# A change to a kernel

A Trainium2 kernel in raw Bass. Each change is traced through the code before it is run; then its result is given, and at the end why.

## The inputs

From the reference program:

~~~python
D_MODEL = 2048
BATCH = 1
SEQ = 256
DEPTH = 1
DEC_BATCH = 8
DEC_SEQ = 8
PAST_LEN = 2048
PAGE_SIZE = 128
N_META = 16
MIX_WIDTH = D_MODEL
GLA_WIDTH = MIX_WIDTH // 2
GLA_HEADS = 4
GLA_DV = GLA_WIDTH // GLA_HEADS
GLA_DK = GLA_DV // 2
GLA_KEY_WIDTH = GLA_HEADS * GLA_DK
GLA_RANK = 16
GLA_GATE_NORM = 16.0
GLA_CHUNK = 64
S5_WIDTH = MIX_WIDTH - GLA_WIDTH
S5_GROUP = 16
S5_GROUPS = S5_WIDTH // S5_GROUP
S5_STATE = 64
N_GROUPS = 4
EXPERTS_PER_GROUP = 8
N_EXPERTS = N_GROUPS * EXPERTS_PER_GROUP
EXPERT_HIDDEN = D_MODEL // 4
TOP_K = 2
EXPERT_BLOCK = 128
EPS = 1e-6
IN_COLS = 2 * GLA_KEY_WIDTH + 2 * GLA_WIDTH + GLA_RANK + S5_WIDTH
kernel_name = 'hymba_gla_s5_hmoe_step'
~~~

The reference program's inputs, by name, type and shape:

~~~text
x_prompt: float32 [1, 256, 2048]
x_sample: float32 [8, 8, 2048]
state_gla: float32 [1, 8, 4, 128, 256]
state_s5_re: float32 [1, 8, 64, 64]
state_s5_im: float32 [1, 8, 64, 64]
meta: float32 [16, 2048]
g_mix: float32 [1, 2048]
w_in: float32 [1, 2048, 4112]
w_gk2: float32 [1, 16, 512]
b_gk: float32 [1, 512]
g_gla: float32 [1, 4, 256]
lam_re: float32 [1, 64, 64]
lam_im: float32 [1, 64, 64]
log_dt: float32 [1, 64]
s5_b_re: float32 [1, 64, 64, 16]
s5_b_im: float32 [1, 64, 64, 16]
s5_c_re: float32 [1, 64, 16, 64]
s5_c_im: float32 [1, 64, 16, 64]
d_skip: float32 [1, 64, 16]
w_glu: float32 [1, 1024, 1024]
b_glu: float32 [1, 1024]
w_out: float32 [1, 2048, 2048]
g_ffn: float32 [1, 2048]
w_rg: float32 [1, 2048, 4]
b_rg: float32 [1, 4]
w_re: float32 [1, 4, 2048, 8]
b_re: float32 [1, 4, 8]
w_gate: float32 [1, 32, 2048, 512]
w_up: float32 [1, 32, 2048, 512]
w_down: float32 [1, 32, 512, 2048]
g_final: float32 [2048]
~~~

## The kernel

This version passes the check below. Parts that the changes do not touch are left out, as marked.

~~~python
import math
from contextlib import ExitStack
import concourse.bass as bass
from concourse import mybir
F32 = mybir.dt.float32
I32 = mybir.dt.int32
U32 = mybir.dt.uint32
BF16 = mybir.dt.bfloat16
ALU = mybir.AluOpType
ACT = mybir.ActivationFunctionType
AX = mybir.AxisListType
D = 2048
# ... lines 13 to 17 left out
TO = SEQ + NS
XT_ROWS = T // 3
XW = 256
H, DK, DV = 4, 128, 256
# ... lines 22 to 24 left out
LC = 4
NCK, NPC, NCO, MC = T // LC, NPRE // LC, TO // LC, N_META // LC
NB = NJ // 4
CL = 32
NCP = (NPRE + CL - 1) // CL
PADT = NCP * CL - NPRE
NCS = NS // CL
NCH = NCP + NCS
SPC = CL // DSEQ
NG, EPG, NE, HID = 4, 8, 32, 512
CAP = 32
EPR = 4
SLOTS = EPR * CAP
NA = 2 * TO
NOVF = (NA - 1) // (CAP + 1)
NROUND = NE // EPR
# ... lines 41 to 43 left out
EPS = 1e-6
# ... lines 45 to 50 left out
NO_ROW = 4096
ARENA = 53188
TILES = ([("u", c) for c in range(8)] + [("a", 0)] + [("q", h) for h in range(4)] + [("k", h) for h in range(4)]
         + [("v", m) for m in range(8)] + [("r", m) for m in range(2)] + [("gk", h) for h in range(4)]
         + [("r", m) for m in range(2, 8)] + [("glu", c) for c in range(8)])
TIDX = {t: i for i, t in enumerate(TILES)}
# ... lines 57 to 74 left out
    def sync(self):
        if self.n:
            self.eng.wait_ge(self.sem, self.n)
class Region:
    def __init__(self, arena, start, size):
        self.arena, self.at, self.end = arena, start, start + size
# ... lines 81 to 94 left out
def build(nc, A):
    ctx = ExitStack()
    with ctx:
        def sem(name):
            return ctx.enter_context(nc.semaphore(name))
        arena = ctx.enter_context(nc.sbuf_tensor("arena", [128, ARENA], F32))
        ps = ctx.enter_context(nc.psum_tensor("ps", [128, 8, 512], F32))
        SIZE_A, SIZE_B, SIZE_C, SIZE_D = 24576, 8192, 5120, 12288
# ... lines 103 to 122 left out
        rT = ra.take(8, TO)
# ... lines 124 to 141 left out
        o_all = Region(arena, at_u, 2688).take(NCH - 1, DV)
# ... lines 143 to 146 left out
        Psel = r.take(3, SLOTS)
# ... lines 148 to 151 left out
        fold, slotL = r.take(128), r.take(128)
# ... lines 153 to 156 left out
        xcol, wrow, wq, rowf, rowc = r.take(1), r.take(1), r.take(1), r.take(1), r.take(1)
# ... lines 158 to 162 left out
        GUs = r.take(HID)
        Hs = r.take(4, CAP)
        HT = r.take(4, CAP)
# ... lines 166 to 168 left out
        mixT = Region(arena, at_c, SIZE_C).take(16, TO)
# ... lines 170 to 173 left out
        row_scale, tok = r.take(128), r.take(3, 2)
# ... lines 175 to 196 left out
        S = r.take(H, DV)
# ... lines 198 to 218 left out
        ident = r.take(128)
# ... lines 220 to 254 left out
        ssum = r.take(16)
# ... lines 256 to 331 left out
        st_added = sem("st_added")
        o_sqrt = sem("o_sqrt")
        o_rstd = sem("o_rstd")
        o_scaled = sem("o_scaled")
        o_turned = sem("o_turned")
        mix_gla = sem("mix_gla")
# ... lines 338 to 360 left out
        weights_used = sem("weights_used")
# ... lines 362 to 368 left out
        gu_copied = sem("gu_copied")
        gu_turned = sem("gu_turned")
        silu_ready = sem("silu_ready")
        hid_ready = sem("hid_ready")
# ... lines 373 to 378 left out
        last_added = sem("last_added")
# ... lines 380 to 382 left out
        fin_ss = [sem(f"fin_ss{t}") for t in range(3)]
        fin_rstd = [sem(f"fin_rstd{t}") for t in range(3)]
# ... lines 385 to 388 left out
        wq_ready = sem("wq_ready")
        rowf_ready = sem("rowf_ready")
# ... lines 391 to 398 left out
        XB = (2, 3, 5, 6)
        OB = ((0, 1, 4), (5, 6, 4))
        FB = (5, 7)
        TR = [128, 128, 64]
# ... lines 403 to 408 left out
        def st_count(c):
            return 2 * min(c, NCP) + 2 * SPC * max(c - NCP, 0)
# ... lines 411 to 415 left out
        def gate_up(i):
            return ps[:, 1, 256 * (i % 2):256 * (i % 2) + 256].rearrange("p (k x t) -> p k x t", k=4, x=2)
# ... lines 418 to 421 left out
        def _(sp):
# ... lines 423 to 426 left out
            def load_chunk(n):
                kind, i = CHUNKS[n]
                if n >= 2:
# ... lines 430 to 432 left out
                    else:
                        sp.wait_ge(proj_done, TIDX[(k0, 2 * i0 + 1)] + 1)
                if kind == "glu":
                    src, dst = w_glu[:, :, 256 * i:256 * i + 256], ring[n % 2][:, 0:2048]
                elif kind == "out":
                    src, dst = w_out[:, :, 256 * i:256 * i + 256], ring[n % 2]
                else:
                    c0 = COL0[kind] + 256 * i
                    src, dst = w_in[:, :, c0:c0 + 256], ring[n % 2]
# ... lines 442 to 446 left out
                sp.dma_start(dst.rearrange("p (k n) -> p k n", n=256), src).then_inc(ring_loaded[n % 2], 16)
# ... lines 448 to 479 left out
            for n in range(2, CIDX[("out", 2)]):
# ... lines 481 to 486 left out
                if n == CIDX[("glu", 2)]:
                    sp.wait_ge(proj_done, TIDX[("glu", 0)])
# ... lines 489 to 491 left out
            def expert_weights(e, first, pieces, fine=False):
                step = 1 if fine else 2
                for j in pieces[::step]:
                    if j < 8:
                        name, at = ("w_gate", "w_up")[j // 2 % 2], 2 * (j // 4) + j % 2
                        src, used = A[name][0].rearrange("e (p k) n -> e p (k n)", k=KT), 4 * (j // 4) + 2 * (j % 2) + 2
                    else:
                        src, at, used = A["w_down"][0].rearrange("e (p k) n -> e p (k n)", k=4), j - 8, j + 1
                    if not fine:
                        used += 2 if j < 8 else 1
                    if first is not None:
                        sp.wait_ge(weights_used, 12 * first + (used - 12))
# ... lines 504 to 506 left out
            sp.wait_ge(st_added, 2 * st_count(NCH))
# ... lines 508 to 511 left out
            def store_rows(c):
                cols = slice(256 * c, 256 * c + 256)
                sp.wait_ge(h_added, 3 * c + 2)
                sp.dma_start(hn_rows[0:SEQ, cols].rearrange("(t p) d -> p t d", p=128), hrow[:, 0:2, cols]).then_inc(hn_stored, 16)
                sp.wait_ge(h_added, 3 * c + 3)
                sp.dma_start(hn_rows[SEQ:TO, cols], hrow[0:NS, 2, cols]).then_inc(hn_stored, 16)
            for i in range(2, 8):
                load_chunk(CIDX[("out", i)])
                if i == 2:
                    sp.wait_ge(mix_gla, 2 * (NCH - 1))
# ... lines 522 to 570 left out
            for t in range(3):
                sp.wait_ge(fin_ready, t + 1)
                sp.dma_start(outs[t], hn[0:TR[t], t, :]).then_inc(y_stored, 16)
            sp.wait_ge(y_scattered, 32)
        @block.gpsimd
        def _(pool):
# ... lines 577 to 585 left out
            keep(ident, [[1, 128]], 0, -1).then_inc(ident_made, 1)
# ... lines 587 to 698 left out
            def cols(tab, a, b):
# ... lines 700 to 752 left out
            for r_, name in enumerate(("re", "im")):
                pool.dma_start(A[f"new_s5_{name}_prompt"].rearrange("l b (j g) p -> (l b j) (g p)", g=2),
                               hlT[0:NJ, 3 * r_, :]).then_inc(stores, 16)
                dst = A[f"new_s5_{name}_sample"].rearrange("l b (j g) p -> (l b j) (g p)", g=2)
                for m in range(2):
                    pool.dma_start(dst[128 * m:128 * m + 128, :], hlT[:, 3 * r_ + 1 + m, :]).then_inc(stores, 16)
            pool.wait_ge(st_added, 2 * st_count(NCH))
# ... lines 760 to 812 left out
            for x in range(4):
                pool.dma_start(gfinX[CAP * x:CAP * x + CAP], A["g_final"][512 * x:512 * x + 512]
                               .rearrange("(a d) -> a d", a=1).broadcast_to([CAP, 512])).then_inc(gains_loaded, 16)
# ... lines 816 to 841 left out
        def _(act):
# ... lines 843 to 849 left out
            def load_table(func):
                st.sync()
                st(sc.activation(warm, ident[0:1, 0:1], func))
# ... lines 853 to 865 left out
            def root(t):
                act.wait_ge(xn_rstd, 2 * t + 1)
                sc.activation(xss[0:XT_ROWS, t:t + 1], xss[0:XT_ROWS, t:t + 1], ACT.Sqrt).then_inc(xn_sqrt, 1)
# ... lines 869 to 916 left out
            def read_y(c):
                act.wait_ge(h_used, c + 1)
                for q in range(4):
                    for i in range(LC):
                        at = zT[32 * q:32 * q + 32, c, i:TO:LC]
                        y = sc.activation(at, ps[32 * i:32 * i + 32, YB[c % 2], NCO * q:NCO * q + NCO], ACT.Copy)
                y.then_inc(y_read, 1)
            def evacuate(p):
# ... lines 925 to 937 left out
                elif kind in "qkv":
# ... lines 939 to 944 left out
                    if kind == "v":
                        h_, dst = i // 2, vT[:, i % 2].rearrange("p c (h i) -> p c h i", i=CL)
                    else:
                        h_, dst = i, kT
# ... lines 949 to 958 left out
                elif kind == "r":
                    sc.activation(rT[:, i, :], src[:, 0:TO], ACT.Silu).then_inc(proj_read, 1)
# ... lines 961 to 964 left out
            def gates():
                act.wait_ge(rotated, 2 * NB)
                act.wait_ge(proj_read, TIDX[("gk", 3)] + 1)
# ... lines 968 to 981 left out
            def copy_v(c):
                act.wait_ge(front_done, c + 1)
                if c >= 2:
                    act.wait_ge(st_done, st_count(c - 1))
                sc.activation(Vn[c % 2], ps[:, 4, 0:DV], ACT.Copy).then_inc(v_copied, 1)
            def read_o(c):
                if c >= 1:
                    act.wait_ge(o_done, c)
                    st(sc.activation(junk, ps[:, 6, 0:DV], ACT.Square, accum_out=gss[:, c - 1:c]))
                    sc.activation(o_all[:, c - 1, :], ps[:, 6, 0:DV], ACT.Copy).then_inc(o_read, 1)
            def scale_o(chunks):
                for c in chunks:
                    sc.activation(o_all[:, c, :], o_all[:, c, :], ACT.Copy, scale=gss[:, 16 + c:17 + c]).then_inc(o_scaled, 1)
            for p in range(len(TILES)):
# ... lines 996 to 1018 left out
                if TILES[p] == ("glu", 5):
                    act.wait_ge(o_sqrt, 1)
                    sc.activation(gss[:, 0:NCH - 1], gss[:, 0:NCH - 1], ACT.Sqrt).then_inc(o_sqrt, 1)
# ... lines 1022 to 1037 left out
            for i in range(8):
                for t in range(3):
# ... lines 1040 to 1042 left out
                    sc.activation(hjunk[0:TR[t]], hrow[0:TR[t], t, 256 * i:256 * i + 256], ACT.Square,
                                  accum_out=ssp[0:TR[t], t, i:i + 1]).then_inc(h_ss, 1)
# ... lines 1045 to 1050 left out
            sc.activation(hss[:, 0:3], hss[:, 0:3], ACT.Sqrt).then_inc(h_rstd, 1)
# ... lines 1052 to 1055 left out
            for i in range(2):
                act.wait_ge(ex_in, i + 1)
                x_ = (x4.rearrange("p t g -> p (t g)"), x1.rearrange("p t g -> p (t g)"))[i]
                sc.activation(x_, x_, ACT.Exp).then_inc(ex_out, 1)
            def expert(m, i, inputs, last=False, ending=False):
                n = EPR * m + i
                if isinstance(n, int) and n == 0:
                    act.wait_ge(small_done, 1)
                act.wait_ge(gu_turned, n + 1)
                sc.activation(Hs, gate_up(i)[:, :, 0, :], ACT.Silu).then_inc(silu_ready, 1)
                if last:
                    return
                first = isinstance(m, int) and m == 0
                if first and i == 0:
                    return
                act.wait_ge(weights_used, 12 * (n + 1))
                if ending:
                    sc.activation(Os3[0:64], ps[0:64, 6, :], ACT.Copy).then_inc(out_a, 2)
                    return
                if not first:
                    act.wait_ge(sc_done, 6 * m)
                for i_ in (0, 1) if first and i == 1 else (i,):
                    for x in range(2):
                        sc.activation(Os[CAP * i_:CAP * i_ + CAP, 512 * x:512 * x + 512],
                                      ps[CAP * x:CAP * x + CAP, 6 + i_ % 2, :], ACT.Copy).then_inc(out_a, 1)
# ... lines 1081 to 1093 left out
            with act.Fori(1, NROUND - 1) as m:
                expert(m, 0, None)
                expert(m, 1, None)
                expert(m, 2, None)
                expert(m, 3, m + 1)
            with act.If(n_over > 0):
                with act.Fori(0, NOP) as o:
                    expert(o + (NROUND - 1), 0, o + (NROUND - 1))
                    for i in range(1, EPR):
                        expert(o + (NROUND - 1), i, None)
                act.nop()
            def token_root(t):
                act.wait_ge(last_added, 2 * (t + 1))
                sc.activation(hn[0:TR[t], t, :], hrow[0:TR[t], t, :], ACT.Square, accum_out=ssum[0:TR[t], 8 + t:9 + t])\
                  .then_inc(fin_rstd[t], 1)
                act.wait_ge(fin_ss[t], 1)
                sc.activation(ssum[0:TR[t], 8 + t:9 + t], ssum[0:TR[t], 8 + t:9 + t], ACT.Sqrt).then_inc(fin_rstd[t], 1)
            m_last = n_over + (NROUND - 1)
            expert(m_last, 0, m_last)
            copy_gains((0, 1, 2, 3))
            expert(m_last, 1, None)
            expert(m_last, 2, None, False, True)
            load_table(ACT.Sqrt)
# ... lines 1117 to 1126 stand in the diff
            act.wait_ge(yq_root, 1)
            sc.activation(ssq[:, 1:2], ssq[:, 1:2], ACT.Sqrt).then_inc(yq_root, 1)
        @block.vector
        def _(dve):
            ve = nc.vector
            st = Steps(dve, dve_steps)
            def mean(t):
                v = xss[0:XT_ROWS, t:t + 1]
                dve.wait_ge(xn_sq, t + 1)
                ve.tensor_scalar(v, v, 1.0 / D, EPS, ALU.mult, ALU.add).then_inc(xn_rstd, 1)
# ... lines 1137 to 1139 left out
            def part(n):
                t, g = n // 4, n % 4
                dve.wait_ge(xn_turned, n + 1)
                ve.tensor_tensor(xnT[:, 4 * g:4 * g + 4, XT_ROWS * t:XT_ROWS * t + XT_ROWS],
                                 ps[:, XB[n % 4], 0:4 * XT_ROWS].rearrange("p (k t) -> p k t", k=4),
# ... lines 1145 to 1235 left out
            def kernel_blocks(c):
# ... lines 1237 to 1250 left out
                for i in range(1, 3):
                    for i_ in range(i):
                        at = 32 * (3 - i + i_)
# ... lines 1254 to 1324 left out
            dve.wait_ge(proj_read, TIDX[("gk", 3)] + 1)
# ... lines 1326 to 1352 left out
            ve.tensor_tensor(bp, bc(lastp, 2, CL), bp, ALU.subtract).then_inc(gate_b, 1)
# ... lines 1354 to 1359 left out
            def front(c):
# ... lines 1361 to 1365 left out
                if c >= 1:
                    dve.wait_ge(st_done, st_count(c))
# ... lines 1368 to 1379 left out
            def add_states(c, which=None):
                sample = c >= NCP
                for s_ in which or range(SPC if sample else 1):
                    dve.wait_ge(st_done, st_count(c) + (4 * (s_ // 2) + 3 + s_ % 2 if sample else 2))
                    for h_ in range(H):
                        b_, at = state_bank(c, s_, h_)
                        if sample:
                            dst = sstate[c - NCP][:, s_, h_]
                            dcol = eb[:, c, h_, DSEQ * s_ + DSEQ - 1:DSEQ * s_ + DSEQ]
                        else:
                            dst, dcol = S[:, h_], eb[:, c, h_, CL - 1:CL]
                        if c == 0 and h_ == 0:
                            dve.wait_ge(masks_made, 3)
                        if h_ == 0 and c >= 1:
                            dve.wait_ge(st_added, 2 * st_count(c))
                        ve.scalar_tensor_tensor(out=dst, in0=dst, scalar=dcol, in1=ps[:, b_, at:at + DV], op0=ALU.mult,
                                                op1=ALU.add).then_inc(st_added, 1)
            def gate_s5(c):
                dve.wait_ge(proj_read, TIDX[("glu", c)] + 1)
                dve.wait_ge(z_ready, 1)
                ve.tensor_tensor(mixT[:, 8 + c, :], glu_t[c % 2], zT[:, c, :], ALU.mult).then_inc(mix_s5, 1)
            for c in range(NCH - 1):
# ... lines 1402 to 1404 left out
                if kind == "glu":
                    gate_s5(i)
                    m = slice(2 * i, 2 * i + 2)
                    st(ve.tensor_tensor(rT[:, m], rT[:, m], bc(ggla[:, m].unsqueeze(2), 2, TO), ALU.mult))
            front(NCH - 1)
            add_states(NCH - 1, range(2))
            dve.wait_ge(o_read, NCH - 1)
            g10 = gss[:, 0:NCH - 1]
            ve.tensor_scalar(g10, g10, 1.0 / DV, EPS, ALU.mult, ALU.add).then_inc(o_sqrt, 1)
            gate_s5(4)
# ... lines 1415 to 1430 stand in the diff
                    dve.wait_ge(wout_done, 3 * i + t + 1)
                    if t < 2:
                        d_ = hrow[:, t, 256 * i:256 * i + 256]
                        ve.tensor_tensor(d_, d_, ps[:, OB[i % 2][t], 0:256], ALU.add).then_inc(h_added, 1)
                    else:
# ... lines 1436 to 1442 left out
            for t in range(3):
                st(ve.tensor_reduce(hss[0:TR[t], t:t + 1], ssp[0:TR[t], t, :], AX.X, ALU.add))
            st.sync()
            ve.tensor_scalar(hss[:, 0:3], hss[:, 0:3], 1.0 / D, EPS, ALU.mult, ALU.add).then_inc(h_rstd, 1)
# ... lines 1447 to 1449 left out
            ve.reciprocal(tok[:, :, 1], hss[:, 0:3]).then_inc(h_rstd, 1)
# ... lines 1451 to 1523 left out
            ve.tensor_scalar(rowid, ps[:, 1, 0:1], -1.0, float(NO_ROW), ALU.mult, ALU.add).then_inc(row_known, 1)
# ... lines 1525 to 1562 left out
            def spread_copies():
                for i, dst in enumerate((slotB, ewtB)):
                    dve.wait_ge(spread_done, i + 1)
                    ve.tensor_copy(dst, ps[:, 4 + 2 * i:6 + 2 * i, 0:TO]).then_inc(spread_copied, 1)
            def way_back(m, column=slotp):
# ... lines 1568 to 1572 left out
                else:
                    dve.wait_ge(whalf, m)
                    ve.tensor_scalar(slotp, slotp, float(SLOTS), None, ALU.add).then_inc(wstep, 1)
# ... lines 1576 to 1582 left out
            def add_part(m, i, last=False):
                t, j = i // 2, i % 2
                b_ = 4 - 2 * j
                dve.wait_ge(sc_done, 6 * m + i + (7 if last else 1))
                d_ = hrow[0:TR[t], t, 1024 * j:1024 * j + 1024]
                ve.tensor_tensor(d_, d_, ps[0:TR[t], b_:b_ + 2, :].rearrange("p b c -> p (b c)"), ALU.add)\
                    .then_inc(last_added if last else sc_added, 1)
            def expert(m, i, inputs, ahead=None, sel=None, column=slotp, ending=False):
                n, first = EPR * m + i, isinstance(m, int) and m == 0
# ... lines 1592 to 1596 left out
                if back:
                    if ahead is not None:
                        name_row(ahead)
                    add_part(m - 1, 0)
                    add_part(m - 1, 1)
                if ending:
                    for x in range(4):
# ... lines 1604 to 1612 stand in the diff
                    add_part(m - 1, 2)
                    add_part(m - 1, 3)
                if i and inputs is not None:
                    x_parts(inputs)
                dve.wait_ge(silu_ready, n + 1)
                ve.tensor_tensor(HT, Hs, gate_up(i)[:, :, 1, :], ALU.mult)\
                    .then_inc(hid_ready, 1)
# ... lines 1620 to 1625 stand in the diff
                    way_back(m, column)
                elif sel is not None and not start:
                    select(sel)
                if start:
                    return
# ... lines 1631 to 1636 stand in the diff
                for i_ in (0, 1) if late else (i,):
                    for x in range(2, 4):
                        ve.tensor_copy(Os[CAP * i_:CAP * i_ + CAP, 512 * x:512 * x + 512],
                                       ps[CAP * x:CAP * x + CAP, 6 + i_ % 2, :]).then_inc(out_b, 1)
                if late:
                    spread_copies()
                    name_row(ahead)
                    way_back(m, column)
            def name_row(m):
                dve.wait_ge(rows_named, m + 1)
                ve.tensor_scalar(row_scale, ident, ps[:, 3, 1:2], None, ALU.mult)
                ve.tensor_scalar(rowid, ps[:, 3, 0:1], -1.0, float(NO_ROW), ALU.mult, ALU.add).then_inc(row_known, 1)
# ... lines 1649 to 1664 left out
            def select(m):
                dve.wait_ge(p_ready, 3 * m)
                ve.tensor_scalar(slot, slot, float(SLOTS), None, ALU.add).then_inc(p_step, 1)
                dve.wait_ge(p_step, m)
                for t in range(3):
                    ve.tensor_scalar(Psel[:, t], slot, destf[:, t, 0:1], None, ALU.is_equal).then_inc(p_half, 1)
                dve.wait_ge(p_half, 3 * m + 3)
                for t in range(3):
                    ve.scalar_tensor_tensor(out=Psel[:, t], in0=slot, scalar=destf[:, t, 1:2], in1=Psel[:, t],
                                            op0=ALU.is_equal, op1=ALU.add).then_inc(p_ready, 1)
            expert(0, 0, 0, None, 1)
            expert(0, 1, None, 1)
            expert(0, 2, None)
            expert(0, 3, 1, None, 2)
            dve.wait_ge(hn_ready, 3)
            n_over = dve.value_load(novf[0:1, 0:1], min_val=0, max_val=NOP)
            with dve.Fori(1, NROUND - 1) as m:
                expert(m, 0, None, m + 1)
                expert(m, 1, None)
                expert(m, 2, None)
                expert(m, 3, m + 1, None, m + 2)
            dve.wait_ge(whalf, NROUND - 1)
            st(ve.tensor_scalar(slotp, slotp, float(SLOTS), None, ALU.add))
            st.sync()
            with dve.If(n_over > 0):
                with dve.Fori(0, NOP) as o:
                    expert(o + (NROUND - 1), 0, o + NROUND, None, o + (NROUND + 1))
                    for i in range(1, EPR):
                        expert(o + (NROUND - 1), i, None)
                dve.nop()
            def last_norm(t):
                rr = slice(0, TR[t])
                x_ = ssum[rr, 8 + t:9 + t]
                dve.wait_ge(fin_rstd[t], 1)
                ve.tensor_scalar(x_, x_, 1.0 / D, EPS, ALU.mult, ALU.add).then_inc(fin_ss[t], 1)
                dve.wait_ge(fin_rstd[t], 2)
                ve.reciprocal(ssum[rr, 12 + t:13 + t], x_).then_inc(fin_ss[t], 1)
                dve.wait_ge(fin_ss[t], 2)
                ve.scalar_tensor_tensor(out=hn[rr, t, :], in0=hrow[rr, t, :], scalar=ssum[rr, 12 + t:13 + t],
                                        in1=gfin[rr], op0=ALU.mult, op1=ALU.mult).then_inc(fin_ready, 1)
            m_last = n_over + (NROUND - 1)
            dve.wait_ge(rconst, 2)
            expert(m_last, 0, None, None, None, slotq)
            dve.wait_ge(wsel_ready, m_last + 1)
            ve.tensor_reduce(wrow, Wsel, AX.X, ALU.add).then_inc(wrow_ready, 1)
            ve.scalar_tensor_tensor(out=Wh, in0=slotB, scalar=slot3, in1=ewtB, op0=ALU.is_equal, op1=ALU.mult)\
                .then_inc(whalf, 1)
            dve.wait_ge(whalf, m_last + 2)
            ve.tensor_tensor(Wsel3, Wh[:, 0], Wh[:, 1], ALU.add).then_inc(wsel_ready, 1)
            expert(m_last, 1, None)
            dve.wait_ge(p_ready, 3 * (m_last + 2))
            for t in range(3):
                ve.tensor_scalar(Psel[:, t], slotL, destf[:, t, 0:1], None, ALU.is_equal).then_inc(p_half, 1)
            dve.wait_ge(p_half, 3 * (m_last + 3))
            for t in range(3):
                ve.scalar_tensor_tensor(out=Psel[:, t], in0=slotL, scalar=destf[:, t, 1:2], in1=Psel[:, t],
                                        op0=ALU.is_equal, op1=ALU.add).then_inc(p_ready, 1)
            expert(m_last, 2, None, None, None, slotp, True)
            n = EPR * m_last + (EPR - 1)
            for x in range(6):
# ... lines 1725 to 1731 stand in the diff
            dve.wait_ge(rowf_ready, 1)
            ve.tensor_tensor(rowf, rowf, xcol, ALU.add).then_inc(rowf_ready, 1)
            dve.wait_ge(rowf_ready, 2)
            ve.tensor_copy(row_p, rowf).then_inc(rows_ready, 1)
            ve.tensor_scalar(rowc, rowf, 4.0 * SEQ, 4.0 * NO_ROW, ALU.is_lt, ALU.mult).then_inc(rowf_ready, 1)
            dve.wait_ge(rowf_ready, 3)
# ... lines 1738 to 1749 stand in the diff
            ve.scalar_tensor_tensor(out=yq, in0=ps[:, 7, :], scalar=wq, in1=hsel, op0=ALU.mult, op1=ALU.add)\
                .then_inc(yq_ready, 1)
            dve.wait_ge(yq_folded, 1)
            ve.tensor_scalar(ssq[:, 1:2], ps[:, 1, 2:3], 1.0 / D, EPS, ALU.mult, ALU.add).then_inc(yq_root, 1)
            dve.wait_ge(yq_root, 2)
# ... lines 1755 to 1761 left out
        def _(pe):
# ... lines 1763 to 1765 left out
            for r_ in range(2):
                te.transpose(ps[:, 4, NJ * r_:NJ * r_ + NJ], lam_ld[:, r_, :], ident[0:NJ, 0:NJ])
            pe.wait_ge(ldt_spread, 1)
            te.transpose(ps[:, 4, 2 * NJ:3 * NJ], ldt_x.rearrange("j g p -> j (g p)"), ident[0:NJ, 0:NJ]).then_inc(prm_turned, 1)
            def repeat_turns(count):
                for k in range(count):
                    te.transpose(ps[:, 7, 0:XT_ROWS], xr[:, 1, k % KT:D:KT], ident[0:XT_ROWS, 0:XT_ROWS])
# ... lines 1773 to 1822 left out
            def s5_in(c):
# ... lines 1824 to 1826 left out
                te.transpose(ps[:, YB[c % 2], TO:TO + 128], KT_, ident).then_inc(pad_turned, 1)
# ... lines 1828 to 1850 left out
            def gla_front(c):
# ... lines 1852 to 1860 left out
                if c > NCP:
                    pe.wait_ge(st_added, 2 * st_count(c))
# ... lines 1863 to 1867 left out
            def gla_back(c):
# ... lines 1869 to 1873 left out
                if c >= 1:
                    pe.wait_ge(st_added, 2 * st_count(c))
# ... lines 1876 to 1879 left out
                if c:
                    te.matmul(ps[:, 6, 0:DV], PTm[c % 2], Vn[c % 2], start=True, stop=False, skip_group_check=True)
                    for s_ in range(SPC if sample else 1):
                        for h_ in range(H):
                            rows = slice(CL * h_, CL * h_ + CL)
                            lhs = qexp[:, h_, s_, :] if sample else qT[:, c, h_, :]
                            rhs = sstate[c - NCP][:, s_, h_] if sample else S[:, h_]
                            last = s_ == (SPC if sample else 1) - 1
                            mm = te.matmul(ps[rows, 6, 0:DV], lhs, rhs, start=False, stop=last, skip_group_check=True)
# ... lines 1889 to 1891 left out
                else:
                    pe.wait_ge(st_done, st_count(c) + 1)
                    states(c, 0, (2, 3)).then_inc(st_done, 1)
            def states(c, s_, heads):
                for h_ in heads:
                    rows = slice(CL * h_, CL * h_ + CL)
                    b_, at = state_bank(c, s_, h_)
                    mm = te.matmul(ps[:, b_, at:at + DV], Kexp[rows, s_, :], Vn[c % 2][rows], start=True, stop=True)
                return mm
            def sample_states(c, s_):
                if s_:
                    pe.wait_ge(st_added, 2 * st_count(c) + 2 * H)
                n = st_count(c) + 2 * s_
                states(c, s_, (0, 1)).then_inc(st_done, 1)
                states(c, s_ + 1, (0, 1)).then_inc(st_done, 1)
                pe.wait_ge(st_done, n + 1)
# ... lines 1908 to 1914 stand in the diff
                    if GLA_BACK[c] == h_:
                        gla_back(c)
                    if GLA_FRONT[c] == h_:
                        gla_front(c)
            for p, (kind, i) in enumerate(TILES):
# ... lines 1920 to 1926 left out
                n = CIDX[(kind, i // 2)] if kind in ("u", "q", "k", "v", "r", "glu") else None
                if n is not None and n >= 1 and i % 2 == 0:
                    pe.wait_ge(ring_loaded[n % 2], 16 * (n // 2 + 1))
                if kind == "glu" and i == 0:
# ... lines 1931 to 1933 left out
                kt = 8 if kind == "glu" else 1 if kind == "gk" else KT
                if kind == "gk":
                    pe.wait_ge(proj_read, TIDX[("a", 0)] + 1)
                for k in range(kt):
# ... lines 1938 to 1954 left out
                    else:
                        w = ring[n % 2][:, 0:256 * kt].rearrange("p (k n) -> p k n", n=256)[:, k, 128 * (i % 2):128 * (i % 2) + 128]
                        x = zT[:, k, :] if kind == "glu" else xnT[:, k, N_META:T] if kind in "qr" else xnT[:, k, :]
                        o = out if kind not in ("q", "r", "glu") else out[:, 0:TO]
                        mm = te.matmul(o, w, x, start=(k == 0), stop=(k == kt - 1))
                    if p == 0 and k % 4 == 3 and k < 15:
                        mm.then_inc(raw_read, 1)
# ... lines 1962 to 1976 stand in the diff
                te.transpose(ps[0:NJ, 2 + r_, 0:128], hl[:, r_, 0, :], ident)
                for m in range(2):
                    mm = te.transpose(ps[:, 2 + r_, 128 + 128 * m:256 + 128 * m],
                                      hl[:, r_, 1 + 4 * m:5 + 4 * m, :].rearrange("p s j -> p (s j)"), ident)
                mm.then_inc(hl_turned, 1)
            def turn_h(i):
# ... lines 1983 to 1987 left out
                for k in range(2):
                    for t in range(2):
                        te.transpose(ps[:, 2 + k, 128 * t:128 * t + 128],
                                     hrow[:, t, 256 * i + 128 * k:256 * i + 128 * k + 128], ident)
                pe.wait_ge(h_added, 3 * i + 3)
                for k in range(2):
                    te.transpose(ps[:, 2 + k, SEQ:TO], hrow[0:NS, 2, 256 * i + 128 * k:256 * i + 128 * k + 128],
                                 ident[0:NS, 0:NS]).then_inc(hn_turned, 1)
            def logits(i):
                pe.wait_ge(wr_ready, 2)
                pe.wait_ge(hnT_ready, 2 * i + 2)
                for k in range(2):
                    mm = te.matmul(ps[64 * k:64 * k + NL, 7, 0:TO], Wr[:, 2 * i + k, :], hT[i % 2][:, k, :],
# ... lines 2001 to 2007 stand in the diff
                w = ring[n % 2].rearrange("p (k n) -> p k n", n=256)
                for t in range(3):
                    if t == 2 and i:
# ... lines 2011 to 2024 stand in the diff
                    if i and t == 1:
                        logits(i - 1)
            def stay_busy(count, cols=512):
                for k in range(count):
                    te.matmul(ps[:, 5, 0:cols], ident, hrow[:, k % 2, 0:cols], start=True, stop=True)
# ... lines 2030 to 2034 left out
            for t in range(3):
                mm = te.transpose(ps[0:TR[t], 4, NL * t:NL * t + NL], logT[:, 0, 128 * t:128 * t + TR[t]], ident[0:NL, 0:NL])
# ... lines 2037 to 2039 left out
            for t in range(4):
                for t2 in range(min(t + 1, 3)):
                    mm = te.matmul(ps[:, 4, NE * t:NE * t + NE], (tri16 if t2 == t else ones16)[0:TR[t2]], M01[0:TR[t2], t2, :],
# ... lines 2043 to 2101 left out
            def add_back(m, i):
                t, j = i // 2, i % 2
                if i == 0:
                    pe.wait_ge(out_a, 2 * EPR * (m + 1))
                    pe.wait_ge(out_b, 2 * EPR * (m + 1))
# ... lines 2107 to 2113 left out
            def add_back_pair(m, i):
                t, j = i // 2, i % 2
                if i == 0:
                    pe.wait_ge(gfin_ready, 4)
                    pe.wait_ge(sc_added, 6 * m)
                    pe.wait_ge(out_a, 2 * EPR * m + 4)
                    pe.wait_ge(out_b, 2 * EPR * m + 4)
                    pe.wait_ge(wsel_ready, m + 1)
                elif t == 1:
                    pe.wait_ge(sc_added, 6 * m + i - 1)
                for x in range(2):
                    mm = te.matmul(ps[0:TR[t], 4 - 2 * j + x, :], Wsel[0:2 * CAP, 128 * t:128 * t + TR[t]],
                                   Os[0:2 * CAP, 1024 * j + 512 * x:1024 * j + 512 * x + 512], start=True, stop=True)
                mm.then_inc(sc_done, 1)
            def add_back_third(m, i):
                t, j = i // 2, i % 2
                if i == 0:
                    pe.wait_ge(out_a, 2 * EPR * m + 6)
                    pe.wait_ge(out_b, 2 * EPR * m + 6)
# ... lines 2133 to 2135 left out
                else:
                    pe.wait_ge(last_added, i - 1)
                for x in range(2):
                    g = slice(CAP * (2 * j + x), CAP * (2 * j + x) + CAP)
                    mm = te.matmul(ps[0:TR[t], 4 - 2 * j + x, :], Wsel3[g, 128 * t:128 * t + TR[t]], Os3[g, :],
                                   start=True, stop=True)
                mm.then_inc(sc_done, 1)
            def take_rows(m):
                pe.wait_ge(p_ready, 3 * (m + 3))
                for t in range(3):
                    te.matmul(ps[:, 1, 0:1], Psel[0:TR[t], t, :], tok[0:TR[t], t, 0:1], start=(t == 0), stop=(t == 2))
                pe.wait_ge(wrow_ready, 1)
                pe.wait_ge(rconst, 2)
                te.matmul(ps[:, 1, 1:2], fold[SLOTS - CAP:SLOTS, :], wrow[SLOTS - CAP:SLOTS], start=True, stop=True)\
                  .then_inc(rows_named, 1)
                pe.wait_ge(last_added, 6)
                for t in range(3):
                    for x in range(4):
                        mm = te.matmul(ps[CAP * x:CAP * x + CAP, 6, :], Psel[0:TR[t], t, CAP * x:CAP * x + CAP],
                                       hrow[0:TR[t], t, 512 * x:512 * x + 512], start=(t == 0), stop=(t == 2))
                mm.then_inc(hsel_done, 1)
            def spread_gains(quarters):
                pe.wait_ge(gains_loaded, 7 * 16)
                for x in quarters:
                    if x >= 2:
                        pe.wait_ge(gfin_ready, x - 1)
                    te.matmul(ps[:, 2 + x % 2, :], ones[CAP * x:CAP * x + 1, :], gfinX[CAP * x:CAP * x + 1, :],
                              start=True, stop=True).then_inc(gains_spread, 1)
            def expert(m, i, inputs, ahead=None, turned=None, over=False, ending=False):
                n, first = EPR * m + i, isinstance(m, int) and m == 0
# ... lines 2166 to 2169 left out
                last = ending and i == EPR - 1
# ... lines 2171 to 2176 left out
                    pe.wait_ge(xT_a, 2 * rows + 2)
                    pe.wait_ge(xT_b, 2 * rows + 2)
                for q in range(4):
                    if start:
                        pe.wait_ge((xT_a, xT_b)[q % 2], q // 2 + 1)
# ... lines 2182 to 2189 stand in the diff
                    elif last or late or (first and i == 2 and q == 1):
                        loads = (3 if q == 1 else 2) if last else n
                        pe.wait_ge(piece_loaded[2 * q - 1], 16 * loads)
                        pe.wait_ge(piece_loaded[2 * q + 1], 16 * loads)
                    for k in range(2):
                        if ending and i == 2 and q == 3 and k == 1:
                            pe.wait_ge(sc_added, 6 * m + 4)
                        for x in range(4):
                            up, at = x // 2, 2 * k + x % 2
                            mm = te.matmul(ps[CAP * x:CAP * x + CAP, 0, :], xt[:, 4 * q + at, CAP * i:CAP * i + CAP],
                                           (next_first[up] if late and q == 0 else wpiece[4 * (q // 2) + 2 * up + q % 2])
                                           [:, HID * at:HID * at + HID],
                                           start=(q == 0 and k == 0), stop=(q == 3 and k == 1))
                        if k == 1:
                            mm.then_inc(weights_used, 2)
# ... lines 2205 to 2211 left out
                            pe.wait_ge(row_known, ahead + 1)
                        add_back(m - 1, 1)
                    if ending and i == 1 and q in (1, 2):
                        pe.wait_ge(sc_added, 6 * m)
                        spread_gains((2 * q - 2, 2 * q - 1))
# ... lines 2217 to 2225 stand in the diff
                elif i and inputs is not None:
                    turn_rows(inputs)
                pe.wait_ge(gu_copied, n + 1)
                if start:
                    pe.wait_ge(rconst, 2)
                for k in range(4):
                    at = 256 * (i % 2) + 2 * CAP * k
# ... lines 2233 to 2238 stand in the diff
                pe.wait_ge(hid_ready, n + 1)
                if first and i == 2:
                    pe.wait_ge(spread_copied, 2)
                if not first or i >= 2:
                    pe.wait_ge(out_a, 2 * (n - 1))
                    pe.wait_ge(out_b, 2 * (n - 1))
                for k in range(4):
                    if k % 2 == 0:
                        pe.wait_ge(piece_loaded[8 + k], 16 * (n + 1))
                    elif last or (late and k == 3):
                        pe.wait_ge(piece_loaded[8 + k], 32 if last and k == 3 else 16)
                    for x in range(4):
                        mm = te.matmul(ps[CAP * x:CAP * x + CAP, 6 + i % 2, :], HT[:, k, :],
# ... lines 2252 to 2257 stand in the diff
            expert(0, 0, 0)
            expert(0, 1, None, 1)
            expert(0, 2, None)
            expert(0, 3, 1)
            pe.wait_ge(small_done, 1)
            n_over = pe.value_load(novf[0:1, 0:1], min_val=0, max_val=NOP)
            with pe.Fori(1, NROUND - 1) as m:
                expert(m, 0, None, m + 1)
                expert(m, 1, None)
                expert(m, 2, None)
                expert(m, 3, m + 1)
            with pe.If(n_over > 0):
                with pe.Fori(0, NOP) as o:
                    for i in range(EPR):
                        expert(o + (NROUND - 1), i, None, None, o + NROUND, True)
                pe.nop()
            for i in range(EPR):
                expert(n_over + (NROUND - 1), i, None, None, NROUND - 1, False, True)
            pe.wait_ge(yq_ss, 1)
            te.matmul(ps[:, 1, 2:3], fold, ssq[:, 0:1], start=True, stop=True).then_inc(yq_folded, 1)
# ... lines 2278 to 2299 left out
~~~

## The check

Each version is built for the chip and then run in the instruction-level simulator with its race detector on. The run must end, and the outputs must be finite and agree with the reference within bounds. A version can fail by a data race, a semaphore race, a deadlock, NaN or inf, wrong values, a read of memory that it has not written, or a refusal by the build. The simulator fills memory that was never written with NaN and refuses most reads of bytes that still belong to an earlier tile. The race detector takes semaphore waits and drains, with what follows from them, as order. Queue order serves between TensorE's matmuls and transposes, except in the row-tile case below; on another engine it does not order a compute instruction's write after an earlier compute instruction's read, whatever the distance. It also counts as data races, when nothing orders them, two engines on one PSUM bank and 32-partition quadrant, reads included; two matmuls from different row tiles of one tiling mode into one bank and quadrant; and two Pool instructions in which different Q7 cores both read or both write the same 16 partitions, the cores being counted from each operand's start partition. A wait on an engine's compute instruction covers its earlier compute instructions. Most reads of SBUF or PSUM bytes last written under another tensor's name are refused, padding included.

## Change 1, to the kernel above

~~~diff
--- before.py
+++ after.py
@@ -1117,10 +1117,10 @@
             for t in range(3):
                 token_root(t)
             load_table(ACT.Silu)
+            expert(m_last, 3, None, True)
+            load_table(ACT.Sqrt)
             act.wait_ge(hsel_done, 1)
             sc.activation(hsel, ps[:, 6, :], ACT.Copy).then_inc(hsel_copied, 1)
-            expert(m_last, 3, None, True)
-            load_table(ACT.Sqrt)
             act.wait_ge(yq_ready, 1)
             act.wait_ge(sc_done, 6 * m_last + 12)
             sc.activation(Os[:, 0:512], yq, ACT.Square, accum_out=ssq[:, 0:1]).then_inc(yq_ss, 1)
@@ -1415,16 +1415,19 @@
             dve.wait_ge(o_sqrt, 2)
             ve.reciprocal(gss[:, 16:16 + NCH - 1], g10).then_inc(o_rstd, 1)
             add_states(NCH - 1, range(2, SPC))
-            for i in range(5, 8):
-                gate_s5(i)
-            st.sync()
-            for c in range(NCH - 1):
-                for hf in range(2):
-                    n = 2 * c + hf
-                    dve.wait_ge(o_turned, n + 1)
-                    dst = mixT[:, hf:8:2, CL * c:CL * c + CL]
-                    ve.tensor_tensor(dst, ps[:, XB[n % 4], 0:128].rearrange("p (h i) -> p h i", i=CL),
-                                     rT[:, hf:8:2, CL * c:CL * c + CL], ALU.mult).then_inc(mix_gla, 1)
+            def mix_o(chunks):
+                for c in chunks:
+                    at, cols = 256 * (c % 2), slice(CL * c, CL * c + CL)
+                    dve.wait_ge(o_turned, 10 if c == 4 else 4 * (c // 2) + 4)
+                    ve.tensor_tensor(mixT[:, 0:8, cols].rearrange("p (h f) i -> p f h i", f=2),
+                                     ps[:, 2 + c // 2, at:at + 256].rearrange("p (f h i) -> p f h i", f=2, i=CL),
+                                     rT[:, 0:8, cols].rearrange("p (h f) i -> p f h i", f=2), ALU.mult).then_inc(mix_gla, 2)
+            gate_s5(5)
+            gate_s5(6)
+            st.sync()
+            mix_o(range(5))
+            gate_s5(7)
+            mix_o(range(5, NCH - 1))
             dve.wait_ge(res_loaded, 48)
             for i in range(8):
                 for t in range(3):
@@ -1604,9 +1607,6 @@
                         add_part(m, x)
                 dve.wait_ge(weights_used, 12 * n + 8)
                 ve.tensor_copy(GUs, ps[:, 0, :]).then_inc(gu_copied, 1)
-                if ending:
-                    add_part(m, 4)
-                    add_part(m, 5)
                 if start:
                     select(sel)
                 if back:
@@ -1620,6 +1620,8 @@
                 if back:
                     add_part(m - 1, 4)
                     add_part(m - 1, 5)
+                if ending:
+                    add_part(m, 4)
                 if late:
                     to_diagonals()
                 elif back:
@@ -1631,6 +1633,7 @@
                 dve.wait_ge(weights_used, 12 * (n + 1))
                 if ending:
                     ve.tensor_copy(Os3[64:128], ps[64:128, 6, :]).then_inc(out_b, 2)
+                    add_part(m, 5)
                     return
                 if not first:
                     dve.wait_ge(sc_done, 6 * m)
@@ -1725,7 +1728,13 @@
                 add_part(m_last, x, True)
             dve.wait_ge(gfin_ready, 4)
             last_norm(0)
+            dve.wait_ge(weights_used, 12 * n + 8)
+            ve.tensor_copy(GUs, ps[:, 0, :]).then_inc(gu_copied, 1)
             last_norm(1)
+            dve.wait_ge(silu_ready, n + 1)
+            ve.tensor_tensor(HT, Hs, gate_up(EPR - 1)[:, :, 1, :], ALU.mult)\
+                .then_inc(hid_ready, 1)
+            last_norm(2)
             dve.wait_ge(rows_named, NROUND + 1)
             ve.tensor_copy(wq, ps[:, 1, 1:2]).then_inc(wq_ready, 1)
             ve.tensor_scalar(rowf, ps[:, 1, 0:1], -4.0, 4.0 * NO_ROW, ALU.mult, ALU.add).then_inc(rowf_ready, 1)
@@ -1738,12 +1747,6 @@
             ve.tensor_tensor(rowc, rowc, rowf, ALU.add).then_inc(rowf_ready, 1)
             dve.wait_ge(rowf_ready, 4)
             ve.tensor_scalar(row_s, rowc, -4.0 * SEQ, None, ALU.add).then_inc(rows_ready, 1)
-            last_norm(2)
-            dve.wait_ge(weights_used, 12 * n + 8)
-            ve.tensor_copy(GUs, ps[:, 0, :]).then_inc(gu_copied, 1)
-            dve.wait_ge(silu_ready, n + 1)
-            ve.tensor_tensor(HT, Hs, gate_up(EPR - 1)[:, :, 1, :], ALU.mult)\
-                .then_inc(hid_ready, 1)
             dve.wait_ge(hsel_copied, 1)
             dve.wait_ge(wq_ready, 1)
             dve.wait_ge(weights_used, 12 * (n + 1))
@@ -1908,7 +1911,17 @@
                 states(c, s_, (2, 3)).then_inc(st_done, 1)
                 pe.wait_ge(st_done, n + 2)
                 states(c, s_ + 1, (2, 3)).then_inc(st_done, 1)
+            def turn_o(chunks):
+                for c in chunks:
+                    for hf in range(2):
+                        at = 256 * (c % 2) + 128 * hf
+                        te.transpose(ps[:, 2 + c // 2, at:at + 128], o_all[:, c, 128 * hf:128 * hf + 128], ident)\
+                          .then_inc(o_turned, 1)
             def gla_half(h_):
+                if h_ == 2 * TIDX[("glu", 7)] + 1:
+                    pe.wait_ge(st_added, 2 * st_count(NCH))
+                    pe.wait_ge(o_scaled, 5)
+                    turn_o(range(5))
                 for c in range(NCH):
                     if c >= NCP and GLA_BACK[c] + 1 == h_:
                         sample_states(c, 2)
@@ -1962,15 +1975,9 @@
                     if p == 0 and k == 3:
                         spread_rstd()
                 mm.then_inc(proj_done, 1)
-            pe.wait_ge(st_added, 2 * st_count(NCH))
-            for c in range(NCH - 1):
-                pe.wait_ge(o_scaled, c + 1)
-                for hf in range(2):
-                    n = 2 * c + hf
-                    if n >= 4:
-                        pe.wait_ge(mix_gla, n - 3)
-                    te.transpose(ps[:, XB[n % 4], 0:128], o_all[:, c, 128 * hf:128 * hf + 128], ident).then_inc(o_turned, 1)
-            pe.wait_ge(mix_gla, 2 * (NCH - 1) - 2)
+            pe.wait_ge(mix_gla, 10)
+            pe.wait_ge(o_scaled, NCH - 1)
+            turn_o(range(5, NCH - 1))
             pe.wait_ge(hl_saved, 2 * NB)
             pe.wait_ge(st_added, 2 * st_count(NCH))
             for r_ in range(2):
@@ -2001,7 +2008,6 @@
                                    start=(i == 0), stop=(i == 7), skip_group_check=True)
                 return mm
             pe.wait_ge(mix_s5, 8)
-            pe.wait_ge(mix_gla, 2 * (NCH - 1))
             for i in range(8):
                 n = CIDX[("out", i)]
                 pe.wait_ge(ring_loaded[n % 2], 16 * (n // 2 + 1))
@@ -2011,14 +2017,17 @@
                         pe.wait_ge(h_added, 3 * i)
                     elif i >= 2:
                         pe.wait_ge(h_added, 3 * (i - 2) + t + 1)
-                    for m in range(16):
+                    for k in range(16):
+                        m = (8 + k) % 16
+                        if i == 0 and t == 0 and m == 0:
+                            pe.wait_ge(mix_gla, 2 * (NCH - 1))
                         if t < 2:
                             mm = te.matmul(ps[:, OB[i % 2][t], 0:256], mixT[:, m, 128 * t:128 * t + 128], w[:, m, :],
-                                           start=(m == 0), stop=(m == 15))
+                                           start=(k == 0), stop=(k == 15))
                         else:
                             for x in range(2):
                                 mm = te.matmul(ps[NS * x:NS * x + NS, OB[i % 2][t], 0:128], mixT[:, m, SEQ:TO],
-                                               w[:, m, 128 * x:128 * x + 128], start=(m == 0), stop=(m == 15))
+                                               w[:, m, 128 * x:128 * x + 128], start=(k == 0), stop=(k == 15))
                     mm.then_inc(wout_done, 1)
                     if i and t == 0:
                         turn_h(i - 1)
@@ -2182,8 +2191,6 @@
                     if last and q < 3:
                         add_back_third(m, 2 * q)
                         add_back_third(m, 2 * q + 1)
-                    if last and q == 2:
-                        take_rows(m)
                     if q % 2 == 0:
                         pe.wait_ge(piece_loaded[2 * q], 16 * (n + 1))
                         pe.wait_ge(piece_loaded[2 * q + 2], 16 * (n + 1))
@@ -2217,9 +2224,6 @@
                     if ending and i == 2 and q == 1:
                         for x in range(4):
                             add_back_pair(m, x)
-                    if ending and i == 2 and q == 3:
-                        add_back_pair(m, 4)
-                        add_back_pair(m, 5)
                 if back:
                     add_back(m - 1, 2)
                     add_back(m - 1, 3)
@@ -2233,6 +2237,10 @@
                     mm = te.matmul(ps[:, 1, at:at + 2 * CAP], GUs[:, k:HID:4], fold2.rearrange("p x t -> p (x t)"),
                                    start=True, stop=True)
                 mm.then_inc(gu_turned, 1)
+                if last:
+                    take_rows(m)
+                if ending and i == 2:
+                    add_back_pair(m, 4)
                 if back:
                     add_back(m - 1, 4)
                     add_back(m - 1, 5)
@@ -2252,6 +2260,8 @@
                                        (next_down[k] if late else wpiece[8 + k])[:, 512 * x:512 * x + 512],
                                        start=(k == 0), stop=(k == 3))
                     mm.then_inc(weights_used, 1)
+                if ending and i == 2:
+                    add_back_pair(m, 5)
                 if late:
                     spread()
                     name_rows(ahead)
~~~

### Trace

1. The hunks in order.
 - ACT tail: `expert(m_last, 3, None, True)` and the Sqrt table load move before the `hsel_done` wait and the `hsel` copy from bank 6.
 - DVE: the 20 `mix_gla` products become 10, in `mix_o`, each incrementing by 2 and reading bank 2 + c//2; `gate_s5(7)` sits between the two calls.
 - DVE `expert`, ending: `add_part(m, 4)` moves behind the HT product, and `add_part(m, 5)` behind the Os3 copy.
 - DVE tail: GUs copy, HT product and `last_norm(2)` move ahead of the `rows_named` wait.
 - PE: `turn_o` runs for chunks 0..4 inside `gla_half`, then for 5..9 after the tiles.
 - PE w_out: contraction order becomes 8..15, 0..7, with one `mix_gla` wait.
 - PE `expert`: `take_rows`, `add_back_pair` 4 and 5 move later.

2. Constants. SEQ = 256, and `hn_rows[SEQ:TO]` uses NS = 64 rows, so TO = 320. NPRE is at most 272 with 16 meta rows; PADT pads to 288, so NCP = 9, NCS = 2, NCH = 11 and NCH - 1 = 10. `o_all` is 2688 >= 10·256. Mixed columns are CL·10 = 320 = TO. This agrees.

3. `mix_o` counts. Each transpose increments `o_turned` by 1, two per chunk. For c = 0, 1 the wait is 4; c = 2, 3 is 8; c = 4 is 10. For c = 5 the wait is 4·2+4 = 12, for c = 6, 7 it is 16, for c = 8, 9 it is 20. Chunk 4 in bank 4 at 0 has increments 9, 10. Chunk 5 has 11, 12, in bank 4 at 256.
 Does the PE write bank 4 for chunk 5 while DVE reads chunk 4 there? The PE waits `mix_gla >= 10` first, and five products of 2 give 10. That closes it. Bank 5 is chunks 6, 7 and bank 6 is chunks 8, 9; the wait of 4 transposes means a bank is complete before DVE reads it.

4. Shapes. The old form took `mixT[:, hf:8:2]`, bank part hf, as (h i). The new output view is p f h i of 0:8 with index h·2+f: the same. The PSUM part is at + 128f + 32h + i, matching `at = 256*(c%2)+128*hf`. One PSUM input, one SBUF input, four-dimensional including the partition. The total per instruction is 256 elements. The operand is legal.

5. `turn_o(range(5))` in the tile loop writes banks 2, 3, 4 at half `2*TIDX[("glu",7)]+1`. Who else uses them then? `copy_v` reads bank 4, `read_o` bank 6, state banks are in left-out `state_bank`, and projection outputs are in left-out lines. The wait `st_added >= 2*st_count(NCH)` says all states were added.
 st_count(11) = 18 + 2·4·2 = 34, as SPC = 32/8 = 4, so the wait is 68. Each `add_states` step adds four: 9·4 + 2·4·4 = 68. That is the full count, and it was the wait before the old transposes too.
 Can it deadlock? All states' matmuls must be issued before that half. The call sits at the start of `gla_half(h_)`, while `sample_states(c, 2)` follows at `GLA_BACK[c] + 1 == h_`. GLA_BACK is left out. DVE's last sample additions `add_states(NCH-1, range(2, SPC))` come after `o_sqrt >= 2` and `reciprocal`; ACT's Sqrt is at the top of TILES[p] == ("glu", 5), or near it. If GLA_BACK[10]+1 precedes this half, nothing blocks.

6. The scaling side: `o_scaled >= 5` needs ACT `scale_o`, whose calls are left out, and `o_rstd`, which DVE issues before the state additions. ACT's place at glu tile 5 is before evacuating glu 7 at the latest; the call may lie after a later tile. Does ACT wait on proj_done of glu 7 before it scales? The half index 2·TIDX+1 is the middle or end of tile glu 7, and if scaling came after evacuating glu 7, the PE would wait before finishing it. The printed lines do not settle this. The partial call `scale_o(chunks)` takes ranges, which suggests pieces, and is unchanged. This is residual uncertainty.

7. DVE order against the same point. DVE runs `gate_s5(4)` before `add_states(10, 2..3)`: it needs glu 4 read, available earlier. Then `gate_s5(5)` and `gate_s5(6)`, then `mix_o(range(5))`, then `gate_s5(7)`. `gate_s5(7)` needs glu 7 evacuated, and the PE finishes glu 7 without `mix_gla`; its `mix_gla >= 10` wait comes after the tiles. No cycle here. The old `st.sync()` before the products covers the rT·ggla steps; it still precedes `mix_o`. For glu 7, that `rT` scaling in the chunk loop is on earlier `kind` entries, left unchanged.

8. Bank 2..4 readers before the early `turn_o`. The old order had XB banks 2, 3, 5, 6 written after all tiles; now banks 2, 3, 4 during glu 7, and 4, 5, 6 after. Does a projection use 2 or 3? The `read_y` banks are YB, and `out` is unseen. Bank 4 is `copy_v`'s Vn source: the DVE's last `st_added` follows states matmuls that waited on v_copied. Bank 6 for chunks 8, 9: `read_o` reads it, and `o_scaled >= 10` follows the last read on ACT. `hl` transposes write banks 2, 3 after `hl_saved`, columns 0..383.

9. Those `hl` transposes now write `ps[0:NJ, 2 + r_, ...]` after `mix_gla >= 10`: all reads of banks 2, 3 (chunks 0..3) are finished at 8. The old wait was 18. This closes.
 W_out then uses OB (0, 1, 4) and (5, 6, 4). For i = 0, t = 0 and t = 1 the banks are 0, 1. Bank 4 is written at t = 2, after the `mix_gla >= 20` wait within t = 0's m = 0. It sits at k = 8; earlier, only bank 0 is written. `m` 8..15 are S5 columns guarded by `mix_s5 >= 8`. Bank 0's former user is a projection; `mix_s5` 8 implies the evacuation of glu 7. `sp` waits on `mix_gla >= 2*(NCH-1)`: still 20.

10. Does any wait depend on a skipped `mix_gla` value? Values 2, 4, ..., 20 come from one queue, so 10 and 20 are exact.

11. Ending, expert 2. PE order: q loop; gate copy wait; fold matmuls; `add_back_pair(m,4)`; `hid_ready`; down projection; `add_back_pair(m,5)`. Pair 4 has t = 2, j = 0, banks 4, 5, with wait `sc_added >= 6m + i - 1` only when `t == 1`, so pairs 4, 5 carry no such wait; the q == 3, k == 1 matmul wait `sc_added >= 6m + 4` still stands and precedes. DVE has added parts 0..3 by then, so banks 2..5 are free. Pair 5 uses banks 2, 3, whose part 3 is within 6m+4. This closes.
 DVE: GUs copy, HT product, `add_part(m,4)` waiting `sc_done 6m+5`, which PE issues after the folds, before `hid_ready`; then the Os3 copy waits `weights_used 12(n+1)`, then part 5 waits `sc_done 6m+6`, issued after. No cycle. PSUM bank 1 is written by folds while DVE uses others.

12. Expert 3 on the PE: for q = 0, `add_back_third(m, 0)` needs banks 4, 5 free of pair 4's reading by DVE, and third 1 needs banks 2, 3 free of pair 5's. The i == 0 branch has waits in left-out lines 2133-2135, including probably `sc_added`. Earlier, DVE's part 5 preceded expert 3's start; now it is issued after the Os3 copy incrementing `out_b` by 2. If the unseen wait is `sc_added >= 6*m + 6`, it holds. The printed waits `out_a`, `out_b` 2·EPR·m + 6 alone would not cover part 5. The left-out lines decide.

13. `take_rows` after expert 3's folds: it waits `last_added >= 6`, delivered by DVE's six parts before the GUs copy. It writes bank 1 columns 0 and 1. Do the folds of i = 3, at bank 1 columns 256..511, collide? `rows` write columns 0:1, outside. But ACT reads `gate_up(3)` from bank 1 after `gu_turned`, while the PE goes straight on to `take_rows` writing bank 1, quadrants 0..3. ACT's Silu and DVE's HT product read bank 1 of all quadrants; what orders the PE?

14. `gu_turned` is incremented by the last fold. The PE then runs `p_ready >= 3(m+3)`, reached by DVE before expert 2; `te.matmul(ps[:, 1, 0:1], ...)`; `wrow_ready`, `rconst`; all already met. `last_added >= 6` comes later still and was met before the GUs copy. `hid_ready` is waited on only after `take_rows`. So `te.matmul(ps[:, 1, 0:1], ...)` and `ps[:, 1, 1:2]` run with nothing ordering them against ACT's `activation(Hs, gate_up(i)...)` or DVE's HT read of bank 1. The previous placement before q = 2's matmuls kept them ahead of the folds, which followed `gu_copied`, so no reader was in the bank.

15. The quadrants match: the PE writes 128 partitions, and `ps[:, 1, ...]` in `gate_up` reads 128. The PSUM page of the Trainium skill says a TensorE write against a ScalarE or VectorE read in one bank and quadrant collides even at disjoint columns. The check counts it as a data race. No unseen line falls between the folds and `take_rows`, since both stand in the last diff context.

16. Other side: DVE's HT read comes after `last_norm(1)`, then `rows_named` is waited only later, so nothing there protects either.

17. Forecast: the conflict on bank 1 is unordered on every schedule and is expected to be reported. Steps 6 and 12 are weaker, resting on left-out lines.

Verdict before the run: it fails with a data race (chance of passing: 6 in 100).

### Result

The version deadlocked.

~~~text
DeadlockException: Deadlock detected!
simulate(): machine quiescent with 19 timeline(s) still parked — deadlock:
  core 0 I-1008: parked on SemWait { wait: SyncWait { sync_type: semaphore, id: 247, ant_name: Some("rows_ready"), wait_mode: sem_ge_imm, wait_value: Some(2), wait_reg: None }, receive_overhead_ns: 8 }
  core 0 I-1980: parked on SemWait { wait: SyncWait { sync_type: semaphore, id: 236, ant_name: Some("fin_ss2"), wait_mode: sem_ge_imm, wait_value: Some(1), wait_reg: None }, receive_overhead_ns: 8 }
  core 0 I-3678: parked on SemWait { wait: SyncWait { sync_type: semaphore, id: 219, ant_name: Some("silu_ready"), wait_mode: sem_ge_reg, wait_value: None, wait_reg: Some("DVE_tmp_3675") }, receive_overhead_ns: 7 }
[cut]
~~~

## Trying a fix

ACT is parked in `token_root(2)` on `fin_ss2` >= 1; its Silu for expert 3 stands after that loop. DVE is parked on `silu_ready`, but the change put this wait before `last_norm(2)`, the only source of `fin_ss2`. Neither can move, and `rows_ready` starves behind DVE. Moving `last_norm(2)` ahead of the Silu wait cures this; that keeps the early GUs copy. Steps 13 to 15 also found `take_rows` writing bank 1 beside the Silu and HT reads. Putting it behind `hid_ready`, whose HT product comes after both reads, cures that. Likewise `add_part(m, 5)` now follows the Os3 copy, so `out_b` no longer covers its reads of banks 2, 3 before the third pass; a printed `sc_added` wait at 6m + 6 covers them whatever the left-out lines hold.

~~~diff
--- before.py
+++ after.py
@@ -1732,8 +1732,8 @@
             ve.tensor_copy(GUs, ps[:, 0, :]).then_inc(gu_copied, 1)
             last_norm(1)
+            last_norm(2)
             dve.wait_ge(silu_ready, n + 1)
             ve.tensor_tensor(HT, Hs, gate_up(EPR - 1)[:, :, 1, :], ALU.mult)\
                 .then_inc(hid_ready, 1)
-            last_norm(2)
             dve.wait_ge(rows_named, NROUND + 1)
             ve.tensor_copy(wq, ps[:, 1, 1:2]).then_inc(wq_ready, 1)
@@ -2140,4 +2140,5 @@
                     pe.wait_ge(out_a, 2 * EPR * m + 6)
                     pe.wait_ge(out_b, 2 * EPR * m + 6)
+                    pe.wait_ge(sc_added, 6 * m + 6)
                     pe.wait_ge(wsel_ready, m + 2)
                 if i < 2:
@@ -2238,6 +2239,4 @@
                                    start=True, stop=True)
                 mm.then_inc(gu_turned, 1)
-                if last:
-                    take_rows(m)
                 if ending and i == 2:
                     add_back_pair(m, 4)
@@ -2246,4 +2245,6 @@
                     add_back(m - 1, 5)
                 pe.wait_ge(hid_ready, n + 1)
+                if last:
+                    take_rows(m)
                 if first and i == 2:
                     pe.wait_ge(spread_copied, 2)
~~~

`last_norm(2)` needs only `token_root(2)`, which stands before the Silu, so the cycle opens. `hid_ready` comes after both bank 1 readers, and DVE needs `rows_named` only after HT, so moving `take_rows` adds no cycle. Part 5 needs only pair 5, issued before expert 3, so the `sc_added` wait can be met. The remaining risk is a race in the early `turn_o` banks or another left-out neighbour that the deadlock hid. Chance of passing: 84 in 100.

The patched version passed the check.

The run confirms that the order of waits now closes and that no race is reported; the patched version was not run on a chip. The patch cures the fault. It gives up `last_norm(2)` running behind the HT product, and the PE now issues `take_rows` between that product and the down projection. Moving only the first `tensor_scalar` for t = 2, with its wait on `fin_rstd[2]`, ahead would by the code also open the cycle. The sentence before the patch that puts the HT product after both reads is loose: the HT product is itself the second read of bank 1, and it is its completion, which raises `hid_ready`, that comes after both. No run tested the `take_rows` or `sc_added` hunk alone; the latter guards against left-out lines and may be redundant.

## Why change 1 failed

The rule comes from the code: each engine runs its own stream in order, so a wait that precedes the increment the other engine needs, on both sides, can never be met. Before the change, `last_norm(2)` stood ahead of the `silu_ready` wait, so ACT could finish all three roots and reach its Silu. A chip would hang too, because no schedule breaks the cycle; not run.

The trace in hindsight. Step 16 looked only for protection of bank 1 and never traced who feeds `silu_ready`. Step 1 noted `last_norm(2)` moving ahead of `rows_named`, but not that it now followed the `silu_ready` wait. The `token_root` loop in the context of the ACT hunk, with the printed body of `token_root`, shows `act.wait_ge(fin_ss[t], 1)` for t = 2 before the Silu.

The bank 1 finding of steps 13 to 15 is sound. Step 17 and the verdict are wrong to expect it to be reported here: ACT and DVE never reach those reads, so this run stops first. The patched version moves `take_rows` and passes, but the cycle was never cured with `take_rows` left in place, so whether the detector would have reported it was not run. Step 15 also misplaces the context: the folds and `take_rows` stand in the last hunk but one, and the last hunk holds the pair 5 call. Step 12 rightly saw that the printed `out_a` and `out_b` waits do not cover part 5; the run does not show whether a left-out line already did.

To carry over. When a change moves work past a wait on one engine, list every increment inside the moved block and check whether the engine that answers that wait needs one of them first, including in lines outside the diff.
